# A change to a kernel

A Trainium2 kernel in raw Bass. Each change is traced through the code before it is run; then its result is given, and at the end why.

## The inputs

From the reference program:

~~~python
D_MODEL = 1024
BATCH = 1
SEQ = 128
DEPTH = 2
DEC_BATCH = 1
DEC_SEQ = 256
PAST_LEN = 128
GRID_W = 64
MIX_W = D_MODEL // 4
N_BRANCH = 4
MLSTM_HEADS = 4
MLSTM_DK = MIX_W // MLSTM_HEADS
MLSTM_DV = MIX_W // MLSTM_HEADS
NA_HEADS = 4
NA_HEAD_DIM = MIX_W // NA_HEADS
NA_WIN_R = 8
NA_WIN_C = 16
DIFF_HEADS = 4
DIFF_V_DIM = MIX_W // DIFF_HEADS
DIFF_QK_DIM = DIFF_V_DIM // 2
SSM_HEADS = 4
SSM_HEAD_DIM = MIX_W // SSM_HEADS
SSM_GROUPS = 2
SSM_STATE = 64
SSM_CONV_K = 5
SSM_CONV_CH = MIX_W + 2 * SSM_GROUPS * SSM_STATE
CHUNK = 64
Q_BLOCK = 128
N_EXPERTS = 16
EXPERT_FF = 1024
CAPACITY_FACTOR = 2
ROPE_BASE = 10000.0
EPS = 1e-6
SPLITS = (MIX_W, MIX_W, MIX_W, MIX_W, 4 * MLSTM_HEADS, MIX_W, MIX_W, MIX_W, MIX_W, MIX_W, MIX_W, MIX_W, SSM_CONV_CH, 2 * SSM_HEADS, N_BRANCH * D_MODEL)
IN_COLS = sum(SPLITS)
kernel_name = 'hybrid_diffusion_mlstm_na_diff_ssd_ec_step'
~~~

The reference program's inputs, by name, type and shape:

~~~text
x_prompt: float32 [1, 128, 1024]
x_sample: float32 [1, 256, 1024]
cache_na_k: float32 [1, 2, 128, 4, 64]
cache_na_v: float32 [1, 2, 128, 4, 64]
cache_diff_k: float32 [1, 2, 128, 4, 64]
cache_diff_v: float32 [1, 2, 128, 4, 64]
state_mlstm_C: float32 [1, 2, 2, 4, 64, 64]
state_mlstm_n: float32 [1, 2, 2, 4, 64]
state_mlstm_m: float32 [1, 2, 2, 4]
state_ssm: float32 [1, 2, 2, 4, 64, 64]
c: float32 [1, 1024]
c_ctx: float32 [1024]
norm1_w: float32 [2, 1024]
norm2_w: float32 [2, 1024]
w_ada: float32 [2, 1024, 6144]
b_ada: float32 [2, 6144]
w_in: float32 [2, 1024, 7448]
mlstm_gate_b: float32 [2, 2, 2, 4]
mlstm_norm_w: float32 [2, 256]
na_qnorm_w: float32 [2, 64]
na_knorm_w: float32 [2, 64]
na_rpb: float32 [2, 4, 15, 31]
diff_qnorm_w: float32 [2, 32]
diff_knorm_w: float32 [2, 32]
diff_lambda: float32 [2, 4, 32]
diff_norm_w: float32 [2, 64]
ssm_conv_w: float32 [2, 5, 512]
ssm_conv_b: float32 [2, 512]
ssm_dt_bias: float32 [2, 2, 4]
ssm_a_log: float32 [2, 2, 4]
ssm_d: float32 [2, 4]
ssm_norm_w: float32 [2, 256]
w_branch: float32 [2, 4, 256, 1024]
w_out: float32 [2, 1024, 1024]
w_router: float32 [2, 1024, 16]
w_gate: float32 [2, 16, 1024, 1024]
w_up: float32 [2, 16, 1024, 1024]
w_down: float32 [2, 16, 1024, 1024]
~~~

## The kernel

This version passes the check below. Parts that the changes do not touch are left out, as marked.

~~~python
import math
from contextlib import ExitStack
import numpy as np
import concourse.bass as bass
from concourse import mybir
F32 = mybir.dt.float32
F32R = mybir.dt.float32r
I32 = mybir.dt.int32
ALU = mybir.AluOpType
ACT = mybir.ActivationFunctionType
AX = mybir.AxisListType
D = 1024
KC = D // 128
L = 2
TT = 3
T = 128 * TT
NE = 16
IN_COLS = 7448
EPS = 1e-6
NEG = -1e30
RING = 4
# ... lines 22 to 43 left out
SEEN = ((((0, 0),), ((1, 128),), ((1, 256), (2, 384))), (((0, 0),), ((1, 128), (2, 256)), ((2, 384),)))
def constants():
# ... lines 46 to 68 left out
    qc = np.arange(128) % 64
    lo = np.clip(qc - 8, 0, 48)[:, None]
    kc = np.arange(64)[None, :]
    put("win", np.where((kc >= lo) & (kc < lo + 16), 0.0, NEG))
# ... lines 73 to 78 left out
    put("eps", EPS)
    put("mhalf", -0.5)
    return c
N_PROJ = 23
PROJ_TILES = ((C_MQ, 512, 4), (C_NQ, 512, 7), (C_XBC, 512, 11), (C_MV, 512, 14), (C_NV, 512, 17), (C_DK, 512, 20), (C_SZ, 256, 23))
JOB_SITES = (("xs", "g0"), ("nq", "g1"), ("na_in", "p0 g2"),
# ... lines 85 to 92 stand in the diff
JOBS = [({"g": "gate", "p": "part", "s": "sum"}[_w[0]], int(_w[1:])) for _part in JOB_ORDER for _w in _part.split()]
NJ = len(JOBS)
def _job_tiles():
    found = [("gate", 0, -1), ("gate", 1, -1), ("ada", 0, -1)]
    found += [("gate", i, JOBS.index(("gate", 4 * i - 5)) + 1) for i in range(2, 8)]
# ... lines 98 to 140 left out
Q_GATE, Q_BRANCH, Q_OUT, NQ = 26, 58, 66, 74
# ... lines 142 to 145 left out
        before = PROJ_TILES[i - 1][2] if i else 0
# ... lines 147 to 158 left out
    tiles = [t[:2] for t in JOB_TILES]
    for j in range(NJ):
        for _ in range(2):
# ... lines 162 to 188 left out
def trunk_program(nc, dr, outs):
    (y_prompt, y_sample, new_na_k, new_na_v, new_diff_k, new_diff_v, new_C, new_n, new_m, new_ssm) = outs
    with ExitStack() as ctx:
        def sb(name, shape):
            return ctx.enter_context(nc.sbuf_tensor(name, shape, F32))
        sem = {n: ctx.enter_context(nc.semaphore(n)) for n in SEMS}
        landed = [ctx.enter_context(nc.semaphore(f"landed{i}")) for i in range(SLOTS)]
        par_in = [ctx.enter_context(nc.semaphore(f"par_in{i}")) for i in range(3)]
        dve_step = ctx.enter_context(nc.semaphore("dve_step"))
        st_dma = {n: ctx.enter_context(nc.semaphore("st_" + n)) for n in ("k", "v", "C", "m", "ssm", "y")}
        spilled = [ctx.enter_context(nc.semaphore(f"spilled{i}")) for i in range(8)]
        gate_in = [ctx.enter_context(nc.semaphore(f"gate_in{i}")) for i in range(4)]
        x_store = nc.dram_tensor("x_store", (L, 128, KC * T), F32, kind="Internal").ap()
        spill = nc.dram_tensor("gates_spill", (L, 8, 128, 3, T), F32, kind="Internal").ap()
        PS = ctx.enter_context(nc.psum_tensor("banks", [128, 8, 512], F32))
# ... lines 204 to 210 left out
        def rounded(v):
            return bass.AP(as_fp32r[v.tensor.name], v.offset, v.ap)
# ... lines 213 to 229 left out
        def RP(name):
            o, w = ROW[name]
            return rowp[:, o:o + w]
# ... lines 233 to 250 left out
        V1 = t([TT, 4, 65])
        MO = t([TT, 256])
        NAQK = t([TT, 512])
# ... lines 254 to 256 left out
        DQK = t([TT, 512])
# ... lines 258 to 260 left out
        QKT = t([4, T])
        XS = t([4, T])
        base_ctx = t.at[0]
        KRAW = t([2, 256])
# ... lines 265 to 267 left out
        t.at[0] = end_ctx
# ... lines 269 to 273 left out
        BM = t([2, 4, 256])
# ... lines 275 to 277 left out
        ED = t([4, 384])
        EDf = ED.rearrange("p a b -> p (a b)")
        XTM = t([TT, 256])
        C0 = t([2, 2, 130])
        H0 = t([256])
        ROWS = t([3, T])
        TM = t([3, T])
        KW = ROWS[:, 1:3, :].rearrange("p a b -> p (a b)")[:, 0:512].rearrange("p (a b c) -> p a b c", a=2, b=4)
        BTM = ROWS[:, 1:3, :].rearrange("p a b -> p (a b)")[:, 512:640]
        base_gates = t.at[0]
        GATES = t([8, T])
        end_mix = t.at[0]
        r = region(base_nv, base_nv + 2 * 768)
        XDT = r([2, TT, 4, 64])
        r = region(base_ctx, end_ctx)
        NUM = r([2 * TT, 4, 65])
        r = region(base_cw, end_cw)
        W1 = r([1536])
        W2 = r([1536])
        WX = work[:, base_cw:base_cw + 2304]
        r = region(base_pr, end_pr)
        PM = r([8, 512])
# ... lines 300 to 304 left out
        r.at[0] = 0
        MIX = r([8, T])
        TMPB = r([4, T])
        GT = [WX[:, 0:1152], WX[:, 1152:2304], r([1152]), r([1152])]
        GT = [v.rearrange("p (a b) -> p a b", a=3) for v in GT]
        RSTD = W2[:, 0:T]
        QF = QKT.rearrange("p a b -> p (a b)")
        CN_OUT = QF[:, 0:520].rearrange("p (a b c) -> p a b c", a=2, b=4)
        SS_OUT = QF[:, 520:1032].rearrange("p (a b) -> p a b", a=8)
        WSMH = GATES[:, 0:1, :].rearrange("p a b -> p (a b)")[:, 0:192].rearrange("p (a b) -> p a b", a=KC)
        GRAW = GATES[:, 1, :]
# ... lines 316 to 322 stand in the diff
        H2M = m([TT, D])
        H2MH = m([TT, D])
        SEL = m([TT, NE, 32])
        SELG = m([TT, NE, 32])
# ... lines 327 to 373 left out
        WS = st([16])
        EMT = st([TT, 8])
        SS = st([TT * 24])
        RS = st([TT * 24])
# ... lines 378 to 393 left out
        def over(ap, axis, n):
            v = ap.unsqueeze(axis)
            shape = list(v.shape)
            shape[axis] = n
            return v.broadcast_to(shape)
# ... lines 399 to 433 left out
        def _(sp):
            def load(key, w, c0=0, width=512):
                slot = LANDING[key][0]
                rows = w.shape[0] // 128
                dst = ring[:, slot, 0:rows * width].rearrange("p (k n) -> p k n", n=width)
# ... lines 439 to 447 left out
            def load_rows(l, i):
# ... lines 449 to 458 left out
                dst = ring[:, slot, :] if slot < RING else (SLOT4 if slot == 4 else SLOT6)
# ... lines 460 to 474 left out
            for l in range(L):
# ... lines 476 to 491 left out
                for h in range(4):
                    for qr in range(4):
                        off = l * 4 * 465 + h * 465 + (7 - qr) * 31 - 48
                        src = bass.AP(dr["rpb_rev"].tensor, off, [[1, 64], [31, 4], [1, 64]])
                        dst = BM[64 * (qr % 2):64 * (qr % 2) + 64, qr // 2, h, :].rearrange("p (a b) -> p a b", a=4)
# ... lines 497 to 519 left out
                    sp.wait_ge(sem["bp_evac"], 8 * (l + 1))
# ... lines 521 to 539 left out
                    sp.wait_ge(sem["bp_evac"], 8 * (l + 1))
# ... lines 541 to 553 left out
            for g in range(6):
                h, t = g // 3, g % 3
                dst = y_prompt[0] if t == 0 else y_sample[0, 128 * (t - 1):128 * t, :]
# ... lines 557 to 560 left out
        def _(pool):
# ... lines 562 to 597 left out
                pool.wait_ge(sem["st_evac"], 3 * l + 2)
# ... lines 599 to 602 left out
                pool.wait_ge(sem["st_evac"], 3 * l + 3)
# ... lines 604 to 607 left out
                    pool.wait_ge(sem["mix_ready"], 8 * l + dc + 1)
# ... lines 609 to 619 left out
        def _(pe):
# ... lines 621 to 665 left out
            for l in range(L):
# ... lines 667 to 736 left out
                def job():
                    j = jobs[0]
                    jobs[0] += 1
                    kind, i = JOBS[j]
                    if j >= 2:
                        pe.wait_ge(sem["job_evac"], NJ * l + j - 1)
                    else:
                        pe.wait_ge(sem["proj_evac"], N_PROJ * l + (19, N_PROJ)[j])
                    if kind == "sum":
                        pe.wait_ge(sem["job_evac"], NJ * l + JOBS.index(("part", i)) + 1)
                        mm = ada_sum(job_bank(j), MPL(i))
                    elif kind == "part":
                        mm = ada_partial(job_bank(j), tile(("mix", l, 7 + [t_[:2] for t_ in JOB_TILES].index(("ada", i)))))
                    else:
                        hi, lo_ = next_quarter()[0]
                        for k in range(KC):
                            mm = three_passes(PS[:, job_bank(j), 0:T], (hi[:, k, :], lo_[:, k, :]), h_in(k), k == 0, k == KC - 1)
                    mm.then_inc(sem["job_out"], 1)
# ... lines 755 to 771 left out
                def na_scores(u):
# ... lines 773 to 779 left out
                    if t == "p":
                        lo = 64 * h
                        for c in range(2):
                            mm = pe.matmul(PS[:, b, c * 128:(c + 1) * 128], NAT[lo:lo + 64, c, 0:128], NAT[lo:lo + 64, 2 + c, 0:128], start=True, stop=True)
                    else:
                        lo, c = 64 * (h % 2), h // 2
# ... lines 786 to 832 left out
                def df_scores(u):
# ... lines 834 to 838 left out
                    for mp in range(2):
                        b = 2 + 2 * (u % 2) + mp
                        lo, c = 32 * ((2 * h + mp) % 4), (2 * h + mp) // 4
# ... lines 842 to 857 left out
                def df_out(u):
                    pe.wait_ge(sem["dpt_evac"], 12 * l + u + 1)
                    if u:
                        pe.wait_ge(sem["do_evac"], 12 * l + u)
                    t, h = dunits[u]
                    vs = [DV[:, 0, h * 64:h * 64 + 64]] if t == 0 else [DV[:, 1, h * 64:h * 64 + 64], DV[:, 2, h * 64:h * 64 + 64], VC[:, 1, h * 64:h * 64 + 64]]
                    for c, v in enumerate(vs):
                        mm = pe.matmul(PS[:, 7, 0:64], PTS[:, u % 2, c * 128:(c + 1) * 128], v, start=(c == 0), stop=(c == len(vs) - 1))
                    mm.then_inc(sem["do_out"], 1)
                for i in range(12):
                    df_scores(i)
                    for _ in range(DF_JOBS[i]):
                        job()
                    if i >= 1:
                        df_turn(i - 1)
                    if i >= 2:
                        df_out(i - 2)
                def scan_scores(kT, qT):
                    pe.matmul(PS[:, 2, 0:128], kT(0), qT(0, 1), start=True, stop=True)
                    pe.matmul(PS[:, 2, 128:384], kT(1), qT(1, 3), start=True, stop=True)
                    pe.matmul(PS[:, 3, 0:256], kT(2), qT(1, 3), start=True, stop=True).then_inc(sem["sT_out"], 1)
                def decay_row(kind, c):
                    h, d = c // 2, c % 2
                    if c >= 4:
                        pe.wait_ge(sem["e_ready"], 16 * l + 8 * kind + c - 3)
# ... lines 883 to 916 stand in the diff
                    mm.then_inc(sem["num_out"], 1)
                pe.wait_ge(sem["num_evac"], 9 * l + 4)
                for c in range(2):
# ... lines 920 to 965 stand in the diff
                pe.wait_ge(sem["num_evac"], 9 * (l + 1))
                for g in range(6):
                    t, half = g // 2, g % 2
                    srcs = (MO, NAQK) if half == 0 else (DQK, SZ)
# ... lines 970 to 972 left out
                job()
                pe.wait_ge(sem["brt_evac"], 6 * (l + 1))
                pe.wait_ge(sem["brt_lo"], 6 * (l + 1))
                for dc in range(8):
                    if dc == 1:
                        pe.wait_ge(sem["job_evac"], NJ * (l + 1))
                    if dc >= 2:
                        pe.wait_ge(sem["bp_evac"], 8 * l + dc - 1)
# ... lines 981 to 988 left out
                for dcs in ((0, 1), (2,), (3,), (4,), (5,), (6,), (7,)):
                    w = {dc: next_quarter()[0] for dc in dcs}
                    if dcs[0] in (0, 2):
                        pe.wait_ge(sem["bp_evac"], 8 * l + 7 + dcs[0] // 2)
# ... lines 993 to 1154 left out
        def _(act):
            def copy(dst, src, scale=1.0):
                return act.activation(dst, src, ACT.Copy, scale=scale)
# ... lines 1158 to 1193 left out
            for l in range(L):
                split = [0]
                def high_parts(until):
                    while split[0] < until:
                        q = split[0]
                        split[0] += 1
                        for i in tiles_begun(q):
                            slot, v = LANDING[("mix", l, i)]
                            act.wait_ge(landed[slot], v)
                        if q >= 4:
                            name, v = quarter_end(l, q - 4)
                            act.wait_ge(sem[name], v)
                        elif l:
                            act.wait_ge(sem["yd_out"], NE * l)
                        else:
                            act.wait_ge(sem["ada_part"], EARLY)
                        for w, hi in quarter(q):
                            ins = copy(rounded(hi), w)
                        ins.then_inc(sem["hi_ready"], 1)
# ... lines 1213 to 1263 left out
                act.activation(LAM[:, 0:2], LAM[:, 0:2], ACT.Exp).then_inc(sem["tm_exp"], 1)
                act.wait_ge(sem["ntr_out"], 4 * l + 1)
                copy(KCT, PS[:, 6, :].rearrange("p (a b) -> p a b", a=4)).then_inc(sem["ntr_evac"], 1)
                jobs = [0]
                def take_job(split=True):
                    j = jobs[0]
                    jobs[0] += 1
                    kind, i = JOBS[j]
                    act.wait_ge(sem["job_out"], NJ * l + j + 1)
                    if kind == "part":
                        ins = copy(MPL(i), PS[:, job_bank(j), :].rearrange("p (a b) -> p a b", a=2))
                    elif kind == "sum":
                        ins = copy(mod[:, 4 * (EARLY + i):4 * (EARLY + i) + 4, :], PS[:, job_bank(j), 0:8].rearrange("p (a b) -> p a b", a=4))
                    else:
                        if 8 <= i:
                            act.wait_ge(spilled[i % 8], 16 * (SPILLED // 8 * l + i // 8))
                        ins = act.activation(GATES[:, i % 8, :], PS[:, job_bank(j), 0:T], ACT.Tanh, scale=0.5)
                    ins.then_inc(sem["job_evac"], 1)
                    if j and JOBS[j - 1][0] == "gate" and JOBS[j - 1][1] < SPILLED:
                        g = JOBS[j - 1][1]
                        act.wait_ge(sem["job_evac"], NJ * l + j)
                        act.dma_start(spill[l, g % 8, :, g // 8, :], GATES[:, g % 8, :]).then_inc(spilled[g % 8], 16)
                    if split:
                        high_parts(AHEAD[j])
# ... lines 1288 to 1291 left out
                copy(BTM, PS[:, 5, 256:384]).then_inc(sem["xtr_evac"], 1)
                take_job()
                for i, b in enumerate((7, 4, 5)):
                    act.wait_ge(sem["ntr_out"], 4 * l + i + 2)
                    copy(NAT[:, :, i * 128:(i + 1) * 128], PS[:, b, :].rearrange("p (a b) -> p a b", a=4)).then_inc(sem["ntr_evac"], 1)
# ... lines 1297 to 1307 left out
                def na_turned(u):
                    act.wait_ge(sem["pt_out"], 10 * l + u + 1)
                    w = 256 if u < 2 else 384
                    copy(PTS[:, u % 2, 0:w], PS[:, 4 + u % 2, 0:w]).then_inc(sem["pt_evac"], 1)
# ... lines 1312 to 1321 left out
                for t in range(TT):
                    act.wait_ge(sem["dtr_out"], 3 * l + t + 1)
                    copy(NAT[:, :, t * 128:(t + 1) * 128], PS[:, 2 + t, :].rearrange("p (a b) -> p a b", a=4)).then_inc(sem["dtr_evac"], 1)
                def df_exp(u):
                    act.wait_ge(sem["d_max"], 12 * l + u + 1)
                    w = 128 if u < 4 else 384
                    for mp in range(2):
                        ins = act.activation(ED[:, 2 * (u % 2) + mp, 0:w], PS[:, 2 + 2 * (u % 2) + mp, 0:w], ACT.Exp,
                                             scale=32 ** -0.5, bias=DMX[:, u % 2, mp:mp + 1], accum_out=DSUM[:, u % 2, mp:mp + 1])
                    ins.then_inc(sem["d_exp"], 1)
                def df_turned(u):
                    act.wait_ge(sem["dpt_out"], 12 * l + u + 1)
                    w = 128 if u < 4 else 384
                    copy(PTS[:, u % 2, 0:w], PS[:, 6, 0:w]).then_inc(sem["dpt_evac"], 1)
                for i in range(13):
                    if i < 12:
                        df_exp(i)
                        for _ in range(DF_JOBS[i]):
                            take_job(False)
# ... lines 1341 to 1368 stand in the diff
                    act.wait_ge(sem["brt_out"], 6 * l + g + 1)
                    copy(rounded(BRT[:, 4 * half:4 * half + 4, t * 128:(t + 1) * 128]), PS[:, 2 + g, :].rearrange("p (a b) -> p a b", a=4)).then_inc(sem["brt_evac"], 1)
# ... lines 1371 to 1387 stand in the diff
                    act.wait_ge(sem["x1_ready"], 8 * l + k + 1)
                    squares(k)
                root(l, 1)
                if l < L - 1:
                    ada_early(l + 1, 0)
                modulate(l, 1)
                for t in range(TT):
                    act.wait_ge(sem["rt_max"], l + 1)
                    ins = act.activation(AFF[:, t, :], PS[:, 7, 16 * t:16 * t + 16], ACT.Exp, bias=RMX[:, t:t + 1], accum_out=RSUM[:, t:t + 1])
                ins.then_inc(sem["rt_exp"], 1)
                for g in range(6):
                    t, half = g // 2, g % 2
                    act.wait_ge(sem["h2t_out"], 6 * l + g + 1)
                    copy(rounded(H2MH[:, t, 512 * half:512 * half + 512]), PS[:, g, :])
                    copy(H2M[:, t, 512 * half:512 * half + 512], PS[:, g, :]).then_inc(sem["h2t_evac"], 1)
                if l < L - 1:
                    ada_early(l + 1, 2)
                for half in range(2):
                    act.wait_ge(sem["xf_out"], 2 * l + half + 1)
                    copy(XF[0:64, half, :], PS[0:64, half, :])
                    copy(XF[64:128, half, :], PS[0:64, 2 + half, :]).then_inc(sem["xf_evac"], 1)
# ... lines 1409 to 1420 left out
                def down_side(e):
# ... lines 1422 to 1425 left out
                    copy(HTT[:, e % 2, :, :], PS[:, 4, :].rearrange("p (a b) -> p a b", a=4)).then_inc(sem["ht_evac"], 1)
                def take_y(e):
# ... lines 1428 to 1435 left out
                    copy(YP[o:o + 32, eb, 512:1024], PS[96:128, b, :]).then_inc(sem["yd_evac"], 1)
                tanh_a(0)
                for q in range(16):
                    act.wait_ge(sem["xg_out"], 18 * l + 2 + q + 1)
                    copy(XG[:, q // 2, 2:NE, q % 2, :], PS[:, 4 + q % 4, 0:448].rearrange("p (a b) -> p a b", b=32)).then_inc(sem["xg_evac"], 1)
# ... lines 1441 to 1458 left out
            for g in range(6):
                h, t = g // 3, g % 3
                act.wait_ge(sem["yt_out"], g + 1)
                copy(YOUT[:, t, 512 * h:512 * h + 512], PS[:, (4, 5, 7, 0, 1, 2)[g], :]).then_inc(sem["yt_evac"], 1)
        @block.vector
        def _(dve):
            steps = [0]
            def step():
                steps[0] += 1
                return steps[0]
            TTo, TS, STT = dve.tensor_tensor, dve.tensor_scalar, dve.scalar_tensor_tensor
            def inverse_root(a, b, scratch):
                x, y, w_ = SS[:, a:b], RS[:, a:b], scratch[:, 0:b - a]
                TS(y.bitcast(I32), x.bitcast(I32), 1, None, ALU.logical_shift_right).then_inc(dve_step, 1)
                dve.wait_ge(dve_step, step())
                TS(y.bitcast(I32), y.bitcast(I32), -1, 0x5F3759DF, ALU.mult, ALU.add).then_inc(dve_step, 1)
                dve.wait_ge(dve_step, step())
                for _ in range(3):
                    STT(w_, y, -0.5, x, ALU.mult, ALU.mult).then_inc(dve_step, 1)
                    dve.wait_ge(dve_step, step())
                    TTo(w_, w_, y, ALU.mult).then_inc(dve_step, 1)
                    dve.wait_ge(dve_step, step())
                    STT(y, w_, 1.5, y, ALU.add, ALU.mult).then_inc(dve_step, 1)
                    dve.wait_ge(dve_step, step())
# ... lines 1483 to 1492 left out
            for l in range(L):
                lam_init = 0.8 - 0.6 * math.exp(-0.3 * l)
# ... lines 1495 to 1642 left out
                for t in range(2):
                    x4 = DQK[:, 1 + t, :].rearrange("p (g c) -> p g c", c=32)
                    cos = over(K("cos")[:, 32 * t:32 * t + 32], 1, 16)
                    TTo(W1[:, 512 * t:512 * t + 512].rearrange("p (g c) -> p g c", c=32), x4, cos, ALU.mult).then_inc(dve_step, 1)
# ... lines 1647 to 1658 left out
                TS(LAM[:, 3:4], LAM[:, 2:3], -lam_init, None, ALU.add).then_inc(sem["dfn_ready"], 1)
                dve.wait_ge(sem["dfn_ready"], l + 1)
                na_s = 64 ** -0.5
                def na_in(u):
# ... lines 1663 to 1666 left out
                    if u < 2:
                        TS(ED[:, 2 + i, 0:256], PS[:, 2 + i, 0:256], na_s, None, ALU.mult).then_inc(dve_step, 1)
# ... lines 1669 to 1671 left out
                    else:
                        t, h = (u - 2) // 4, (u - 2) % 4
                        TS(ED[:, 2 + i, 256:384], PS[:, 2 + i, 256:384], na_s, None, ALU.mult)
                        STT(ED[:, 2 + i, 0:256], PS[:, 2 + i, 0:256], na_s, BM[:, t, h, :], ALU.mult, ALU.add).then_inc(dve_step, 1)
                        dve.wait_ge(dve_step, step())
                        dve.tensor_reduce(SMX[:, i, 0:1], ED[:, 2 + i, :], AX.X, ALU.max, negate=True).then_inc(sem["s_read"], 1)
# ... lines 1678 to 1696 left out
                def df_max(u):
# ... lines 1698 to 1701 left out
                    dve.tensor_reduce(SMX[:, i, :], PS[:, 2 + 2 * i:4 + 2 * i, 0:w], AX.X, ALU.max, negate=True).then_inc(dve_step, 1)
                    dve.wait_ge(dve_step, step())
                    TS(DMX[:, i, :], SMX[:, i, :], 32 ** -0.5, None, ALU.mult).then_inc(sem["d_max"], 1)
                def df_mix(u):
# ... lines 1706 to 1712 left out
                    STT(ED[:, 2 * i, 0:w], ED[:, 2 * i + 1, 0:w], DREC[:, i, 1:2], ED[:, 2 * i, 0:w], ALU.mult, ALU.add).then_inc(sem["d_ready"], 1)
                def df_take(u):
                    dve.wait_ge(sem["do_out"], 12 * l + u + 1)
                    t, h = u // 4, u % 4
                    dve.tensor_copy(DQK[:, t, h * 64:h * 64 + 64], PS[:, 7, 0:64]).then_inc(sem["do_evac"], 1)
# ... lines 1718 to 1724 left out
                def head_norm(src, n, c, scale, eps, power, lo):
                    w_ = W2[:, 0:n * c].rearrange("p (a b) -> p a b", a=n)
                    TTo(w_, src, src, ALU.mult).then_inc(dve_step, 1)
                    dve.wait_ge(dve_step, step())
                    dve.tensor_reduce(SS[:, 0:n], w_, AX.X, ALU.add).then_inc(dve_step, 1)
                    dve.wait_ge(dve_step, step())
# ... lines 1731 to 1748 stand in the diff
                        k = 16 * l + 8 * kind + c
                        dve.wait_ge(sem["row_out"], k + 1)
                        if c >= 2:
                            dve.wait_ge(sem["pm_ready"], k - 1)
                        row = PS[:, 4 + c % 4, :]
                        e = EDf[:, 512 * (c % 2):512 * (c % 2) + 512]
                        bias = [tmn[:, t, d, kind, h:h + 1] for t in range(TT)]
                        M = K("mask")
                        STT(e[:, 0:128], row[:, 0:128], bias[0], M[:, 0:128] if d == 0 else M[:, 256:384], ALU.subtract, ALU.add)
                        if d == 0:
                            STT(e[:, 128:384], row[:, 128:384], bias[1], M[:, 0:256], ALU.subtract, ALU.add)
                            ins = STT(e[:, 384:512], row[:, 256:384], bias[2], M[:, 0:128], ALU.subtract, ALU.add)
                        else:
                            STT(e[:, 128:256], row[:, 128:256], bias[1], M[:, 256:384], ALU.subtract, ALU.add)
                            ins = STT(e[:, 256:512], row[:, 128:384], bias[2], M[:, 128:384], ALU.subtract, ALU.add)
                        ins.then_inc(sem["e_ready"], 1)
                    def scored(c):
                        h, d = c // 2, c % 2
                        k = 16 * l + 8 * kind + c
                        dve.wait_ge(sem["e_exp"], k + 1)
                        dve.wait_ge(sem["sT_out"], 6 * l + (h + 1 if kind == 0 else 5 + h // 2))
                        e = EDf[:, 512 * (c % 2):512 * (c % 2) + 512]
                        dve.tensor_copy(WS[:, 8 * kind + 4 * d + h:8 * kind + 4 * d + h + 1], e[:, 127:128] if d == 0 else e[:, 0:1])
                        if d == 0:
                            TTo(PM[:, c, 0:384], e[:, 0:384], PS[:, 2, 0:384], ALU.mult)
                            ins = TTo(PM[:, c, 384:512], e[:, 384:512], PS[:, 3, 128:256], ALU.mult)
                        else:
                            TTo(PM[:, c, 0:256], e[:, 0:256], PS[:, 2, 0:256], ALU.mult)
                            ins = TTo(PM[:, c, 256:512], e[:, 256:512], PS[:, 3, 0:256], ALU.mult)
                        ins.then_inc(sem["pm_ready"], 1)
                    exponent(0)
                    for c in range(1, 8):
                        exponent(c)
                        scored(c - 1)
                    scored(7)
                decays(0)
                for i, (t, d, b, bq) in enumerate(((0, 0, 2, None), (0, 1, 3, None), (1, 0, 4, 5), (1, 1, 6, 7), (2, 0, 2, 3), (2, 1, 4, 5))):
                    dve.wait_ge(sem["num_out"], 9 * l + i + 1)
                    dst = NUM[:, 2 * t + d, :, :]
                    src = PS[:, b, 0:260].rearrange("p (a b) -> p a b", a=4)
                    if bq is None:
                        ins = dve.tensor_copy(dst, src)
                    else:
                        qc = PS[:, bq, 0:260].rearrange("p (a b) -> p a b", a=4)
                        TTo(dst, qc, over(WPT[:, t, 4 * d:4 * d + 4], 2, 65), ALU.mult).then_inc(dve_step, 1)
                        dve.wait_ge(dve_step, step())
                        ins = TTo(dst, dst, src, ALU.add)
                    ins.then_inc(sem["num_evac"], 1)
                dve.wait_ge(sem["kt_out"], l + 1)
                for d in range(2):
                    ins = TTo(KW[:, d, :, :], PS[:, 6, 0:256].rearrange("p (a b) -> p a b", a=4), over(WS[:, 4 * d:4 * d + 4], 2, 64), ALU.mult)
                ins.then_inc(sem["kw_ready"], 1)
                dve.wait_ge(st_dma["v"], 32 * (l + 1))
                for d in range(2):
                    for t in range(TT):
# ... lines 1804 to 1809 stand in the diff
                STT(SS[:, 0:24], den, -1.0, den, ALU.mult, ALU.max).then_inc(dve_step, 1)
                dve.wait_ge(dve_step, step())
                TTo(SS[:, 0:24], SS[:, 0:24], emt, ALU.max).then_inc(dve_step, 1)
                dve.wait_ge(dve_step, step())
                dve.reciprocal(SS[:, 0:24], SS[:, 0:24]).then_inc(dve_step, 1)
                dve.wait_ge(dve_step, step())
                hn = W2.rearrange("p (a b) -> p a b", a=24)
                TTo(hn, NUM[:, :, :, 0:64].rearrange("p a b c -> p (a b) c"), over(SS[:, 0:24], 2, 64), ALU.mult).then_inc(dve_step, 1)
                dve.wait_ge(dve_step, step())
                hs = NUM.rearrange("p a b c -> p (a b c)")[:, 0:768].rearrange("p (a b) -> p a b", b=64)
                h2 = W2.rearrange("p (t d h c) -> p t d (h c)", t=TT, d=2, h=4)
# ... lines 1821 to 1823 left out
                head_norm(hs, 12, 64, 4.0 / 64, 4 * EPS, 4 * l + 3, 0)
                TTo(hs, hs, over(RS[:, 0:12], 2, 64), ALU.mult).then_inc(dve_step, 1)
                dve.wait_ge(dve_step, step())
                TTo(hs3, hs3, over(RP("mlstm_norm"), 1, TT), ALU.mult).then_inc(dve_step, 1)
                dve.wait_ge(dve_step, step())
# ... lines 1829 to 1844 stand in the diff
                        ins.then_inc(dve_step, 1)
                        dve.wait_ge(dve_step, step())
                        for d in range(2):
                            w_ = W2[:, 0:512].rearrange("p (g d c) -> p g d c", g=2, d=2)[:, :, d, :]
                            y3 = Y[:, t, :].rearrange("p (g c) -> p g c", g=2)
# ... lines 1850 to 1858 stand in the diff
                TTo(Y, Y, SZ[:, :, :], ALU.mult).then_inc(dve_step, 1)
                dve.wait_ge(dve_step, step())
                head_norm(Y, 3, 256, 1.0 / 256, 4 * EPS, 4 * (l + 1), 0)
                TTo(Y, Y, over(RS[:, 0:3], 2, 256), ALU.mult).then_inc(dve_step, 1)
                dve.wait_ge(dve_step, step())
                TTo(SZ[:, :, :], Y, over(RP("ssm_norm"), 1, TT), ALU.mult).then_inc(sem["br_ready"], 1)
                dve.wait_ge(sem["job_evac"], NJ * l + JOBS.index(("sum", 7)) + 1)
                TTo(mod[:, 16:48, :], mod[:, 16:48, :], over(CP("b_ada")[:, 16:48], 2, 2), ALU.add).then_inc(dve_step, 1)
                dve.wait_ge(dve_step, step())
                STT(amp[:, 1, :, :], mod[:, 32:40, :], 1.0, over(CP("norm2"), 2, 2), ALU.add, ALU.mult)
                TS(mod[:, 16:24, :], mod[:, 16:24, :], 0.5, None, ALU.mult)
                TS(mod[:, 40:48, :], mod[:, 40:48, :], 0.5, None, ALU.mult).then_inc(dve_step, 1)
                dve.wait_ge(dve_step, step())
                for g in range(6):
# ... lines 1873 to 1875 left out
                    TTo(rounded(BRTL[o]), PS[:, 2 + g, :].rearrange("p (a b) -> p a b", a=4), rounded(BRT[o]), ALU.subtract).then_inc(sem["brt_lo"], 1)
                dve.wait_ge(sem["brt_evac"], 6 * (l + 1))
                for name, k in (("k", 2), ("v", 2), ("C", 4), ("ssm", 1)):
                    dve.wait_ge(st_dma[name], 16 * k * (l + 1))
                dve.memset(TMPB[:, 0, 0:1], 0.0).then_inc(sem["tokens_free"], 1)
                dve.wait_ge(sem["tokens_free"], l + 1)
                for dc in range(8):
# ... lines 1883 to 1897 stand in the diff
                    dve.wait_ge(sem["wo_out"], 8 * l + dc + 1)
                    for g, (a, b) in enumerate(segs):
                        ins = STT(xT[:, dc, a:b], PS[:, 5 - dc % 4, a:b], mod[:, 16 + dc, g:g + 1], xT[:, dc, a:b], ALU.mult, ALU.add)
                    ins.then_inc(sem["x1_ready"], 1)
# ... lines 1902 to 1906 left out
                dve.tensor_reduce(RMX, PS[:, 7, 0:48].rearrange("p (a b) -> p a b", a=TT), AX.X, ALU.max, negate=True).then_inc(sem["rt_max"], 1)
# ... lines 1908 to 1910 left out
                TTo(AFF, AFF, over(RSUM, 2, NE), ALU.mult).then_inc(sem["aff_ready"], 1)
# ... lines 1912 to 1920 left out
                TS(MSK[0:NE, :], WK[0:NE, :], 0.0, None, ALU.is_lt).then_inc(dve_step, 1)
# ... lines 1922 to 1928 left out
                TS(POS, PS[:, 7, 0:48].rearrange("p (a b) -> p a b", a=TT), -1.0, None, ALU.add).then_inc(dve_step, 1)
                dve.wait_ge(dve_step, step())
                for t in range(TT):
                    TTo(rounded(SEL[:, t, :, :]), over(K("iota"), 1, NE), over(POS[:, t, :], 2, 32), ALU.is_equal).then_inc(sem["sel_ready"], 1)
# ... lines 1933 to 1945 left out
                for e in range(NE):
# ... lines 1947 to 1955 left out
                    STT(SA, TH, 1.0, PS[:, 2 * (e % 2), :], ALU.add, ALU.mult).then_inc(dve_step, 1)
# ... lines 1957 to 2013 left out
~~~

## The check

Each version is built for the chip and then run in the instruction-level simulator with its race detector on. The run must end, and the outputs must be finite and agree with the reference within bounds. A version can fail by a data race, a semaphore race, a deadlock, NaN or inf, wrong values, a read of memory that it has not written, or a refusal by the build. The simulator fills memory that was never written with NaN and refuses most reads of bytes that still belong to an earlier tile. The race detector takes semaphore waits and drains, with what follows from them, as order. Queue order serves between TensorE's matmuls and transposes, except in the row-tile case below; on another engine it does not order a compute instruction's write after an earlier compute instruction's read, whatever the distance. It also counts as data races, when nothing orders them, two engines on one PSUM bank and 32-partition quadrant, reads included; two matmuls from different row tiles of one tiling mode into one bank and quadrant; and two Pool instructions in which different Q7 cores both read or both write the same 16 partitions, the cores being counted from each operand's start partition. A wait on an engine's compute instruction covers its earlier compute instructions. Most reads of SBUF or PSUM bytes last written under another tensor's name are refused, padding included.

## Change 1, to the kernel above

~~~diff
--- before.py
+++ after.py
@@ -85,8 +85,8 @@
              ("na", "s0"), ("na", "g3"), ("na", "p1"), ("na", "g4"), ("na", "s1"), ("na", "g5"), ("na", "p2"), ("na", "g6"), ("na", "s2"), ("na", "g7"),
              ("df", "g8"), ("df", "g9"), ("df", "g10"), ("df", "g11"), ("df", "g12"), ("df", "g13"),
              ("df", "g14"), ("df", "g15"), ("df", "g16"), ("df", "g17"), ("df", "g18"), ("df", "g19"),
-             ("scan0", "p3 g20 s3 g21 p4 s4 g22"), ("state0", "p5 g23"), ("scan1", "g24 s5 p6 g25 s6 g26 g27"), ("state1", "g28"),
-             ("tail", "p7 g29 s7 g30"), ("branch", "g31"))
+             ("scan0", "g20"), ("scan0", "p3"), ("scan0", "g21 s3"), ("scan0", "g22"), ("scan0", "p4 g23"),
+             ("state0", "s4 p5"), ("scan1", "g24"), ("scan1", "s5 g25"), ("state1", "p6 g26 s6"), ("tail", "g27 p7 g28 s7 g29 g30"), ("branch", "g31"))
 JOB_ORDER = tuple(_s[1] for _s in JOB_SITES)
 NA_JOBS = [len(_s[1].split()) for _s in JOB_SITES if _s[0] == "na"]
 DF_JOBS = [len(_s[1].split()) for _s in JOB_SITES if _s[0] == "df"]
@@ -316,7 +316,7 @@
         HH_IN = xT
         MIXH = work[:, base_qk:base_qk + KC * T].rearrange("p (a b) -> p a b", a=KC)
         def MPL(i):
-            return KRAW if i % 2 == 0 else NAQK[:, 1:3, 256:512]
+            return KRAW if i < 3 else NAQK[:, 1:3, 256:512]
         m = region(0, WORK)
         XG = m([KC, NE, 2, 32])
         base_sel = m.at[0]
@@ -883,34 +883,52 @@
                     r = 32 * kind + 64 * d + h
                     pe.matmul(PS[:, 4 + c % 4, 0:T], ident[:, r:r + 1].broadcast_to([128, 128]), ROWS[:, 0, :], start=True, stop=True)\
                         .then_inc(sem["row_out"], 1)
+                def scores(kind, i):
+                    if kind == 0:
+                        lo, ch = 64 * (i % 2), i // 2
+                        scan_scores(lambda s_: QKT[lo:lo + 64, 2 + ch, s_ * 128:(s_ + 1) * 128],
+                                    lambda a, b: QKT[lo:lo + 64, ch, a * 128:b * 128])
+                    else:
+                        lo = 64 * i
+                        scan_scores(lambda s_: XS[lo:lo + 64, 2, s_ * 128:(s_ + 1) * 128],
+                                    lambda a, b: XS[lo:lo + 64, 3, a * 128:b * 128])
+                def over_keys(dst, h, pairs, v):
+                    for i, (d, ks, off) in enumerate(pairs):
+                        mm = pe.matmul(dst, PM[:, 2 * h + d, off:off + 128], v(d, ks), start=(i == 0), stop=(i == len(pairs) - 1))
+                    return mm
                 df_turn(11)
                 df_out(10)
                 pe.wait_ge(sem["d_exp"], 12 * (l + 1))
-                for c in range(8):
-                    decay_row(0, c)
-                    if 1 <= c <= 6:
-                        job()
-                    if c == 1:
-                        df_out(11)
-                        pe.wait_ge(sem["do_evac"], 12 * (l + 1))
-                    if c % 2 == 0:
-                        h = c // 2
-                        lo, ch = 64 * (h % 2), h // 2
-                        if c:
-                            pe.wait_ge(sem["pm_ready"], 16 * l + c)
-                        scan_scores(lambda s_: QKT[lo:lo + 64, 2 + ch, s_ * 128:(s_ + 1) * 128],
-                                    lambda a, b: QKT[lo:lo + 64, ch, a * 128:b * 128])
+                decay_row(0, 0)
+                decay_row(0, 1)
+                scores(0, 0)
+                df_out(11)
+                pe.wait_ge(sem["do_evac"], 12 * (l + 1))
+                decay_row(0, 2)
+                decay_row(0, 3)
                 job()
-                def over_keys(dst, pairs, v):
-                    for i, (d, ks, off) in enumerate(pairs):
-                        mm = pe.matmul(dst, PM[:, 2 * h + d, off:off + 128], v(d, ks), start=(i == 0), stop=(i == len(pairs) - 1))
-                    return mm
+                job()
+                pe.wait_ge(sem["pm_ready"], 16 * l + 2)
+                scores(0, 1)
+                decay_row(0, 4)
+                decay_row(0, 5)
+                job()
+                job()
+                pe.wait_ge(sem["pm_ready"], 16 * l + 4)
+                scores(0, 2)
+                decay_row(0, 6)
+                decay_row(0, 7)
+                job()
+                pe.wait_ge(sem["pm_ready"], 16 * l + 6)
+                scores(0, 3)
+                job()
+                job()
                 pe.wait_ge(sem["pm_ready"], 16 * l + 8)
                 for i, (t, d, b, bq) in enumerate(((0, 0, 2, None), (0, 1, 3, None), (1, 0, 4, 5), (1, 1, 6, 7), (2, 0, 2, 3), (2, 1, 4, 5))):
                     if i >= 4:
                         pe.wait_ge(sem["num_evac"], 9 * l + i - 2)
                     for h in range(4):
-                        mm = over_keys(PS[:, b, 65 * h:65 * h + 65], [(d, ks, off) for ks, off in SEEN[d][t]], lambda _, ks: V1[:, ks, h, :])
+                        mm = over_keys(PS[:, b, 65 * h:65 * h + 65], h, [(d, ks, off) for ks, off in SEEN[d][t]], lambda _, ks: V1[:, ks, h, :])
                     if bq is not None:
                         for ch in range(2):
                             mm = pe.matmul(PS[:, bq, 130 * ch:130 * ch + 130], QKT[:, ch, t * 128:(t + 1) * 128], C0[:, ch, d, :], start=True, stop=True)
@@ -920,46 +938,52 @@
                     mm = pe.transpose(PS[:, 6, c * 128:(c + 1) * 128], QKT[:, 2 + c, 0:128], ident)
                 mm.then_inc(sem["kt_out"], 1)
                 job()
+                job()
                 pe.wait_ge(sem["kw_ready"], 2 * l + 1)
                 pe.wait_ge(sem["num_evac"], 9 * l + 5)
                 for d in range(2):
                     for h in range(4):
                         mm = pe.matmul(PS[0:64, 7 if d == 0 else 2, 65 * h:65 * h + 65], KW[:, d, h, :], V1[:, 0, h, :], start=True, stop=True)
                 mm.then_inc(sem["st_out"], 1)
+                pe.wait_ge(sem["num_evac"], 9 * l + 6)
+                decay_row(1, 0)
+                decay_row(1, 1)
+                decay_row(1, 2)
+                pe.wait_ge(sem["st_evac"], 3 * l + 2)
+                scores(1, 0)
+                decay_row(1, 3)
                 job()
-                pe.wait_ge(sem["st_evac"], 3 * l + 2)
-                pe.wait_ge(sem["num_evac"], 9 * l + 6)
-                for c in range(8):
-                    decay_row(1, c)
-                    if 1 <= c <= 6:
-                        job()
-                    if c % 4 == 0:
-                        lo = 64 * (c // 4)
-                        if c:
-                            pe.wait_ge(sem["pm_ready"], 16 * l + 8 + c)
-                        scan_scores(lambda s_: XS[lo:lo + 64, 2, s_ * 128:(s_ + 1) * 128],
-                                    lambda a, b: XS[lo:lo + 64, 3, a * 128:b * 128])
+                decay_row(1, 4)
+                decay_row(1, 5)
+                job()
+                job()
+                decay_row(1, 6)
+                decay_row(1, 7)
+                pe.wait_ge(sem["pm_ready"], 16 * l + 12)
+                scores(1, 1)
+                job()
+                job()
                 job()
                 pe.wait_ge(sem["pm_ready"], 16 * l + 16)
-                for t, b, bq in ((0, 2, None), (1, 3, (4, 5)), (2, 6, (7, 2))):
+                for t, b in ((0, 2), (1, 3), (2, 6)):
                     for h in range(4):
-                        mm = over_keys(PS[:, b, 64 * h:64 * h + 64], [(d, ks, off) for d in range(2) for ks, off in SEEN[d][t]],
+                        mm = over_keys(PS[:, b, 64 * h:64 * h + 64], h, [(d, ks, off) for d in range(2) for ks, off in SEEN[d][t]],
                                        lambda d, ks: XDT[:, d, ks, h, :])
-                    if bq is not None:
-                        for g in range(2):
-                            if t == 2 and g == 1:
-                                pe.wait_ge(sem["num_evac"], 9 * l + 7)
-                            mm = pe.matmul(PS[:, bq[g], 0:256], XS[64 * g:64 * g + 64, 3, t * 128:(t + 1) * 128], H0[64 * g:64 * g + 64, :], start=True, stop=True)
-                    mm.then_inc(sem["num_out"], 1)
-                job()
+                    if t == 0:
+                        mm.then_inc(sem["num_out"], 1)
+                for g, b in ((0, 4), (1, 7)):
+                    for t in (1, 2):
+                        o = 256 * (t - 1)
+                        mm = pe.matmul(PS[:, b, o:o + 256], XS[64 * g:64 * g + 64, 3, t * 128:(t + 1) * 128], H0[64 * g:64 * g + 64, :], start=True, stop=True)
+                        if g == 1:
+                            mm.then_inc(sem["num_out"], 1)
                 pe.wait_ge(sem["kw_ready"], 2 * l + 2)
-                pe.wait_ge(sem["num_evac"], 9 * l + 8)
                 for d in range(2):
                     for h in range(4):
                         c = 4 * d + h
-                        mm = pe.matmul(PS[0:64, 3, 64 * c:64 * c + 64], KW[:, d, h, :], BTM[:, 64 * (h // 2):64 * (h // 2) + 64], start=True, stop=True)
+                        mm = pe.matmul(PS[0:64, 5, 64 * c:64 * c + 64], KW[:, d, h, :], BTM[:, 64 * (h // 2):64 * (h // 2) + 64], start=True, stop=True)
                 mm.then_inc(sem["st_out"], 1)
-                for _ in range(4):
+                for _ in range(6):
                     job()
                 pe.wait_ge(sem["br_ready"], l + 1)
                 pe.wait_ge(sem["st_evac"], 3 * (l + 1))
@@ -1341,28 +1365,32 @@
                     if i >= 1:
                         df_turned(i - 1)
                     high_parts(AHEAD[jobs[0] - 1])
-                def combos(kind, taken):
-                    for _ in range(taken[0]):
+                def decayed(kind, c):
+                    act.wait_ge(sem["e_ready"], 16 * l + 8 * kind + c + 1)
+                    i = c % 2
+                    act.activation(EDf[:, 512 * i:512 * i + 512], EDf[:, 512 * i:512 * i + 512], ACT.Exp).then_inc(sem["e_exp"], 1)
+                for c in range(8):
+                    decayed(0, c)
+                    if c >= 2:
                         take_job()
-                    for c in range(8):
-                        act.wait_ge(sem["e_ready"], 16 * l + 8 * kind + c + 1)
-                        i = c % 2
-                        act.activation(EDf[:, 512 * i:512 * i + 512], EDf[:, 512 * i:512 * i + 512], ACT.Exp).then_inc(sem["e_exp"], 1)
-                        for _ in range(taken[c + 1]):
-                            take_job()
-                combos(0, (2, 0, 1, 1, 1, 1, 0, 1, 0))
+                take_job()
                 act.activation(W1[:, 0:768].rearrange("p (a b) -> p a b", a=TT), MO[:, :, :], ACT.Tanh, scale=0.5)
                 act.activation(W1[:, 768:1536].rearrange("p (a b) -> p a b", a=TT), SZ[:, :, :], ACT.Tanh, scale=0.5).then_inc(sem["tanh_out"], 1)
+                take_job()
                 take_job()
                 act.wait_ge(sem["st_out"], 2 * l + 1)
                 for d in range(2):
                     copy(CN_OUT[0:64, d, :, :], PS[0:64, 7 if d == 0 else 2, 0:260].rearrange("p (a b) -> p a b", a=4)).then_inc(sem["st_evac"], 1)
+                for c in range(8):
+                    decayed(1, c)
+                    if 2 <= c <= 4:
+                        take_job()
                 take_job()
-                combos(1, (2, 1, 1, 0, 1, 1, 0, 1, 0))
+                take_job()
                 take_job()
                 act.wait_ge(sem["st_out"], 2 * l + 2)
-                copy(SS_OUT[0:64, :, :], PS[0:64, 3, :].rearrange("p (a b) -> p a b", a=8)).then_inc(sem["st_evac"], 1)
-                for _ in range(4):
+                copy(SS_OUT[0:64, :, :], PS[0:64, 5, :].rearrange("p (a b) -> p a b", a=8)).then_inc(sem["st_evac"], 1)
+                for _ in range(6):
                     take_job()
                 for g in range(6):
                     t, half = g // 2, g % 2
@@ -1371,17 +1399,18 @@
                 take_job()
                 for slot in spilled:
                     act.wait_ge(slot, 16 * (SPILLED // 8) * (l + 1))
-                for dc in range(8):
+                for dc in range(4):
                     if dc == 0:
                         act.wait_ge(sem["br_ready"], l + 1)
                     if dc == 2:
                         act.wait_ge(sem["tokens_free"], l + 1)
-                    if dc >= 4:
-                        high_parts(Q_BRANCH + dc + 1)
-                        act.wait_ge(sem["mix_ready"], 8 * l + dc - 3)
                     act.dma_start(GT[dc % 4], spill[l, dc]).then_inc(gate_in[dc % 4], 16)
-                for dc in range(4, 8):
+                for dc in range(8):
                     high_parts(Q_BRANCH + dc + 5)
+                    act.wait_ge(sem["bp_evac"], 8 * l + dc + 1)
+                    copy(rounded(MIXH[:, dc, :]), MIX[:, dc, :]).then_inc(sem["mix_ready"], 1)
+                    if dc < 4:
+                        act.dma_start(GT[dc], spill[l, dc + 4]).then_inc(gate_in[dc], 16)
                 for k in range(KC):
                     if k < 4:
                         high_parts(Q_OUT + k + 5)
@@ -1731,18 +1760,6 @@
                     TS(SS[:, 0:n], SS[:, 0:n], scale, eps, ALU.mult, ALU.add).then_inc(dve_step, 1)
                     dve.wait_ge(dve_step, step())
                     inverse_root(0, n, W2[:, 1464:1536])
-                dve.wait_ge(sem["do_evac"], 12 * (l + 1))
-                dve.tensor_copy(W1[:, 0:768].rearrange("p (a b) -> p a b", a=TT), DQK[:, :, 0:256]).then_inc(dve_step, 1)
-                dve.wait_ge(dve_step, step())
-                o3 = W1[:, 0:768].rearrange("p (a b) -> p a b", b=64)
-                head_norm(o3, 12, 64, 1.0 / 64, EPS, 4 * l + 2, 0)
-                TTo(o3, o3, over(RS[:, 0:12], 2, 64), ALU.mult).then_inc(dve_step, 1)
-                dve.wait_ge(dve_step, step())
-                for t in range(TT):
-                    ins = STT(DQK[:, t, 0:256].rearrange("p (a b) -> p a b", a=4), W1[:, 256 * t:256 * t + 256].rearrange("p (a b) -> p a b", a=4), 1.0 - lam_init,
-                              over(RP("diff_norm"), 1, 4), ALU.mult, ALU.mult)
-                ins.then_inc(dve_step, 1)
-                dve.wait_ge(dve_step, step())
                 def decays(kind):
                     def exponent(c):
                         h, d = c // 2, c % 2
@@ -1804,6 +1821,11 @@
                         ins = TTo(XDT[:, d, t, :, :], XTM[:, t, :].rearrange("p (a b) -> p a b", a=4), over(DTM[:, t, 4 * d:4 * d + 4], 2, 64), ALU.mult)
                 ins.then_inc(dve_step, 1)
                 dve.wait_ge(dve_step, step())
+                decays(1)
+                dve.wait_ge(sem["pm_ready"], 16 * (l + 1))
+                for d in range(2):
+                    ins = TTo(KW[:, d, :, :], XDT[:, d, 0, :, :], over(WS[:, 8 + 4 * d:12 + 4 * d], 2, 64), ALU.mult)
+                ins.then_inc(sem["kw_ready"], 1)
                 dve.wait_ge(sem["num_evac"], 9 * l + 6)
                 den = NUM[:, :, :, 64:65].rearrange("p a b c -> p (a b c)")
                 emt = EMT.rearrange("p a b -> p (a b)")
@@ -1829,16 +1851,31 @@
                 dve.wait_ge(sem["tanh_out"], 1 + (l + 1))
                 STT(MO[:, :, :], W1[:, 0:768].rearrange("p (a b) -> p a b", a=TT), 1.0, hs3, ALU.add, ALU.mult).then_inc(dve_step, 1)
                 dve.wait_ge(dve_step, step())
-                decays(1)
+                dve.wait_ge(sem["do_evac"], 12 * (l + 1))
+                o4 = DQK[:, :, 0:256].rearrange("p t (h c) -> p t h c", h=4)
+                w4 = W2[:, 0:768].rearrange("p (t h c) -> p t h c", t=TT, h=4)
+                TTo(w4, o4, o4, ALU.mult).then_inc(dve_step, 1)
+                dve.wait_ge(dve_step, step())
+                dve.tensor_reduce(SS[:, 0:12], W2[:, 0:768].rearrange("p (a b) -> p a b", a=12), AX.X, ALU.add).then_inc(dve_step, 1)
+                dve.wait_ge(dve_step, step())
+                TS(SS[:, 0:12], SS[:, 0:12], 1.0 / 64, EPS, ALU.mult, ALU.add).then_inc(dve_step, 1)
+                dve.wait_ge(dve_step, step())
+                inverse_root(0, 12, W2[:, 1464:1536])
+                TTo(o4, o4, over(RS[:, 0:12].rearrange("p (t h) -> p t h", t=TT), 3, 64), ALU.mult).then_inc(dve_step, 1)
+                dve.wait_ge(dve_step, step())
+                for t in range(TT):
+                    ins = STT(o4[:, t, :, :], o4[:, t, :, :], 1.0 - lam_init, over(RP("diff_norm"), 1, 4), ALU.mult, ALU.mult)
+                ins.then_inc(dve_step, 1)
+                dve.wait_ge(dve_step, step())
                 Y = NUM.rearrange("p a b c -> p (a b c)")[:, 0:768].rearrange("p (t c) -> p t c", t=TT)
-                for t, b, bq in ((0, 2, None), (1, 3, (4, 5)), (2, 6, (7, 2))):
-                    dve.wait_ge(sem["num_out"], 9 * l + 7 + t)
+                for t, b, bq in ((0, 2, None), (1, 3, (4, 7)), (2, 6, (4, 7))):
+                    dve.wait_ge(sem["num_out"], 9 * l + (7, 9, 9)[t])
                     y4 = Y[:, t, :].rearrange("p (a b) -> p a b", a=4)
                     TTo(y4, XTM[:, t, :].rearrange("p (a b) -> p a b", a=4), over(RP("ssm_d"), 2, 64), ALU.mult).then_inc(dve_step, 1)
                     dve.wait_ge(dve_step, step())
                     if bq is not None:
                         for g in range(2):
-                            qc = PS[:, bq[g], 0:256].rearrange("p (a b c) -> p a b c", a=2, b=2)
+                            qc = PS[:, bq[g], 256 * (t - 1):256 * t].rearrange("p (a b c) -> p a b c", a=2, b=2)
                             for d in range(2):
                                 w_ = W2[:, 256 * g + 128 * d:256 * g + 128 * d + 128].rearrange("p (b c) -> p b c", b=2)
                                 ins = TTo(w_, qc[:, d, :, :], over(WPT[:, t, 8 + 4 * d + 2 * g:8 + 4 * d + 2 * g + 2], 2, 64), ALU.mult)
@@ -1850,9 +1887,6 @@
                             TTo(y3, y3, w_, ALU.add).then_inc(dve_step, 1)
                             dve.wait_ge(dve_step, step())
                     TTo(Y[:, t, :], Y[:, t, :], PS[:, b, 0:256], ALU.add).then_inc(sem["num_evac"], 1)
-                for d in range(2):
-                    ins = TTo(KW[:, d, :, :], XDT[:, d, 0, :, :], over(WS[:, 8 + 4 * d:12 + 4 * d], 2, 64), ALU.mult)
-                ins.then_inc(sem["kw_ready"], 1)
                 dve.wait_ge(sem["num_evac"], 9 * (l + 1))
                 STT(SZ[:, :, :], W1[:, 768:1536].rearrange("p (a b) -> p a b", a=TT), 1.0, SZ[:, :, :], ALU.add, ALU.mult).then_inc(dve_step, 1)
                 dve.wait_ge(dve_step, step())
@@ -1883,15 +1917,15 @@
                     dve.wait_ge(sem["bp_out"], 8 * l + dc + 1)
                     dve.wait_ge(gate_in[dc % 4], 16 * (2 * l + dc // 4 + 1))
                     b = 4 - 4 * (dc % 2)
-                    STT(TMPB[:, 0:3, :], GT[dc % 4], 1.0, PS[:, b:b + 3, 0:T], ALU.add, ALU.mult)
-                    STT(TMPB[:, 3, :], GATES[:, dc, :], 1.0, PS[:, b + 3, 0:T], ALU.add, ALU.mult).then_inc(sem["bp_evac"], 1)
+                    STT(PS[:, b:b + 2, 0:T], GT[dc % 4][:, 0:2, :], 1.0, PS[:, b:b + 2, 0:T], ALU.add, ALU.mult)
+                    STT(TMPB[:, 0, :], GT[dc % 4][:, 2, :], 1.0, PS[:, b + 2, 0:T], ALU.add, ALU.mult)
+                    STT(TMPB[:, 1, :], GATES[:, dc, :], 1.0, PS[:, b + 3, 0:T], ALU.add, ALU.mult).then_inc(dve_step, 1)
+                    dve.wait_ge(dve_step, step())
+                    TTo(PS[:, b, 0:T], PS[:, b, 0:T], TMPB[:, 0, :], ALU.add)
+                    TTo(TMPB[:, 1, :], PS[:, b + 1, 0:T], TMPB[:, 1, :], ALU.add).then_inc(dve_step, 1)
+                    dve.wait_ge(dve_step, step())
+                    TTo(MIX[:, dc, :], PS[:, b, 0:T], TMPB[:, 1, :], ALU.add).then_inc(sem["bp_evac"], 1)
                     dve.wait_ge(sem["bp_evac"], 8 * l + dc + 1)
-                    TTo(TMPB[:, 0:2, :], TMPB[:, 0:2, :], TMPB[:, 2:4, :], ALU.add).then_inc(dve_step, 1)
-                    dve.wait_ge(dve_step, step())
-                    TTo(MIX[:, dc, :], TMPB[:, 0, :], TMPB[:, 1, :], ALU.add).then_inc(dve_step, 1)
-                    dve.wait_ge(dve_step, step())
-                    dve.tensor_copy(rounded(MIXH[:, dc, :]), MIX[:, dc, :]).then_inc(sem["mix_ready"], 1)
-                    dve.wait_ge(sem["mix_ready"], 8 * l + dc + 1)
                 for dc in range(8):
                     if dc == 0:
                         dve.wait_ge(sem["x_moved"], 32 * (l + 1))
~~~

### Trace

**1. Hunks in order.**
- `JOB_SITES`: jobs after `g19` are reordered and moved between sites.
- `MPL`: partials 0 to 2 use `KRAW`, the rest `NAQK[:, 1:3, 256:512]`.
- PE: `scores` and an `over_keys` taking `h`; scan 0 and scan 1 are unrolled; the scan 1 outputs use banks 2, 3, 6, 4, 7 and state 1 uses bank 5.
- ACT: `decayed` replaces `combos`, the state 1 copy reads bank 5, and ACT now writes `MIXH` and increments `mix_ready`.
- DVE: the diff norm moves after the `MO` product and works in place in `DQK`; `decays(1)` and the second `KW` move ahead of the mLSTM norm; the `Y` loop reads new banks.
- DVE branch: products formed in place in PSUM, and `bp_evac` moved to the `MIX` write.

**2. Job counts.** scan0 lists g20, p3, g21, s3, g22, p4, g23: seven. PE calls 2+2+1+2 = 7; ACT takes one at each of c = 2..7 and one after, 7. state0 has 2: PE 2, ACT 2 after the tanh pair. scan1 has 3: PE 1+2, ACT c = 2, 3, 4. state1 has 3: PE 3; ACT three `take_job()` before `st_out`. tail has 6 and 6. The new lines still hold g20..g31, p3..p7 and s3..s7 once each. The counts agree.

**3. Does scan 0 deadlock?** PE job j waits until job j-2 is evacuated; a sum waits for its own part.
- First: rows 0 and 1, then scores 0, need only `d_exp`. `df_out(11)` follows, then rows 2 and 3, g20 and p3. `pm_ready` 2 needs `e_exp` 2, which ACT gives at c = 1 with no job before it.
- Middle: s3 needs p3's evacuation, taken after `decayed(0, 3)`. That needs `e_ready` 4, hence row 3 (issued) and `pm_ready` 2.
- Last: g23 needs g22, taken at c = 6; `e_ready` 7 needs row 6, already issued. `pm_ready` 8 needs `e_exp` 8, which precedes the take of p4.

No cycle appears in these lines.

**4. Scan 1 likewise.** `st_evac` 3l+2 comes from ACT after s4 and p5, both issued before `st_out`. g24 is taken at c = 2: `e_ready` 11 needs `pm_ready` 9, hence `sT_out` 6l+5, which PE gives before row 3. g25 needs g24 (c = 2). s6 needs p6, taken after c = 7; `decayed(1, 7)` needs row 7 and pm values that hang on scores(1, 1), issued before p6. This closes. The weight splits through `AHEAD`, `JOB_TILES` and `quarter_end` are in lines left out; they are derived from `JOBS`, but their waits cannot be checked here.

**5. Banks in the scans.** Row c >= 4 waits for `e_ready` c-3, the read of row c-4 in the same bank. Row (0, 2) in bank 6 follows `df_out(11)`, which waits for `dpt_evac` 12; row (0, 3) in bank 7 follows `do_evac` 12. Rows (1, 0..2) in 4, 5, 6 follow `num_evac` 9l+6 and `kw_ready`, the latter covering the kt read of bank 6. Row (1, 3) in bank 7 follows `st_evac` 3l+2, covering the CN copy. Scores of opposite row halves in banks 2 and 3 are separated by the `pm_ready` 2, 4, 6 and 12 waits. No conflict.

**6. Do the new scan 1 outputs collide?** `pm_ready` 16l+16 covers all reads of banks 2 to 7 by the exponents and scores. Bank 4 takes only rows 0-63 (g = 0) and bank 7 only rows 64-127 (g = 1), so two row tiles never share a bank. In bank 4 the two t values fill columns 0-255 and 256-511, each a single start matmul; the Trainium skill says `first_mm` clears bits, not data, so the first half survives. `num_out` rises at t = 0 (9l+7) and twice at g = 1, to 9l+9. DVE waits 7, 9, 9, so banks 3, 6, 4, 7 are complete before reading. State 1 goes to bank 5, read by ACT alone. The dropped `num_evac` waits guarded reuse of banks 2 and 3 that no longer occurs, and the transposes still wait for `num_evac` 9(l+1) and `st_evac` 3(l+1).

**7. The earlier second `KW`.** Can it overwrite a `KW` that PE still reads? `scored(0)` of kind 1 waits for `sT_out` 6l+5, which follows the state 0 matmuls on PE. The `WS` values and `XDT` are covered by `pm_ready` 16(l+1) and the step wait. `PM` of kind 0 is no longer read: DVE had waited for `num_out` 9l+6.

**8. `KRAW` and `NUM`.** `NUM` is laid from `base_ctx`, where `KRAW` begins, and now lives through scan 1. Could a partial destroy it? p3 and later go to `NAQK`, so only p0..p2, all in the attention phase, use `KRAW`; s2 precedes `num_out` on PE. In each buffer the next part's copy follows `job_out` of a part issued after the preceding sum: s3 before p4, s4 before p5, s5 before p6, s6 before p7. Closed.

**9. Diff norm moved.** Removing the old block also removes DVE's `do_evac` wait before `decays(0)`. `exponent(1)` writes `EDf` 512:1024, overlapping `ED[:, 2]` that `df_turn(11)` reads. Only DVE raises `do_evac`, so `df_take(11)`, which waits for `do_out` 12, was already issued before; that covers the turn. The in-place `o4` has three free dimensions; a skill page describes `tensor_tensor` as three 3-D patterns, with partitions carried separately. `RS` as [3, 4] broadcast to 64 matches `o4`. Each dependent step waits on `dve_step`. `W2` is free after the mLSTM work, and the normed `DQK` is read by PE only after `br_ready`.

**10. Branch arithmetic.** Each DVE instruction has one PSUM tensor input and fp32 output, so the Trainium skill's PSUM rule (a second PSUM input reads as zeros) is respected, including `TTo(MIX, PS[b], TMPB1)`. Products 0 and 1 remain in b and b+1, 2 and 3 go to `TMPB`; the sum is p0+p2+(p1+p3). Steps are separated by waits. PE reuses a bank pair at dc+2 after `bp_evac`, now raised after the last PSUM read. The first wo banks 5 and 4 wait for 7, bank 3 for 8.

**11. ACT as `MIXH` writer.** `bp_evac` dc+1 orders the `MIX` write before the copy, and DVE has already passed `tokens_free`, which covers stores from the underlying buffers. `mix_ready` has one incrementing engine. `GT[dc]` is reloaded after `bp_evac` dc+1, covering its reads; `gate_in` gets two increments per layer. DVE dc = 4 needs the reload issued at ACT dc = 0. `high_parts(Q_BRANCH + dc + 5)` reaches quarter 62 at dc = 0, needing the end of quarter 58, which PE dc = 0 can supply. At dc = 7 it reaches 69, needing 65. PE at dc = 4 needs 62, done at ACT dc = 0. No cycle. Pool's `mix_ready` wait inherits both writes.

**12. Forecast.** No fault follows from the printed lines. The riskiest new access is the earlier second `KW` write, closed by `scored(0)` waiting on `sT_out` 6l+5. The residual risk is the hidden tile-landing and split schedule under the new job order. A pass is expected.

Verdict before the run: it passes the check (chance of passing: 82 in 100).

### Result

The version passed the check. It also gave the right result on a Trainium2 chip.

## Why change 1 passed

A near version failed with a data race:

~~~text
PsumBankConflict: PSUM bank conflict (core 0): PE WRITE(banks) and the earlier PE WRITE(banks) both use PSUM bank 4, partitions 0-31, and nothing orders them: the earlier instruction is PE instruction #1718 and engine PE is only synchronized with PE instructions through #1669. PSUM collision: two Tensor Engine matmuls from different row tiles (stationary operands at SBUF partitions 0 and 64, tiling mode 64x128) write the same PSUM bank quadrant (partitions 0-127 and 0-127) without ordering. The PE array runs different row tiles of one tiling mode concurrently; on trn2 this is NRT error 1004 (PSUM_COLLISION) at 4 or more fp32 columns per matmul and silently wrong sums at 1-2 columns.
[cut]
~~~

From that version to this one (the hunks that bear on the fault; 2 others are left out):

~~~diff
--- before.py
+++ after.py
@@ -966,12 +966,16 @@
                 job()
                 pe.wait_ge(sem["pm_ready"], 16 * l + 16)
-                for t, b, bq in ((0, 2, None), (1, 3, 4), (2, 6, 7)):
+                for t, b in ((0, 2), (1, 3), (2, 6)):
                     for h in range(4):
                         mm = over_keys(PS[:, b, 64 * h:64 * h + 64], h, [(d, ks, off) for d in range(2) for ks, off in SEEN[d][t]],
                                        lambda d, ks: XDT[:, d, ks, h, :])
-                    if bq is not None:
-                        for g in range(2):
-                            mm = pe.matmul(PS[:, bq, 256 * g:256 * g + 256], XS[64 * g:64 * g + 64, 3, t * 128:(t + 1) * 128], H0[64 * g:64 * g + 64, :], start=True, stop=True)
-                    mm.then_inc(sem["num_out"], 1)
+                    if t == 0:
+                        mm.then_inc(sem["num_out"], 1)
+                for g, b in ((0, 4), (1, 7)):
+                    for t in (1, 2):
+                        o = 256 * (t - 1)
+                        mm = pe.matmul(PS[:, b, o:o + 256], XS[64 * g:64 * g + 64, 3, t * 128:(t + 1) * 128], H0[64 * g:64 * g + 64, :], start=True, stop=True)
+                        if g == 1:
+                            mm.then_inc(sem["num_out"], 1)
                 pe.wait_ge(sem["kw_ready"], 2 * l + 2)
                 for d in range(2):
~~~

The easiest place to break is the pair of scan 1 matmuls against `H0`. Their operands start at partition `64 * g` and span 64 partitions, so g = 0 and g = 1 are different row tiles of one tiling mode. The check's rule, restated by the message, is that two such matmuls may not write one PSUM bank and quadrant unordered; the Trainium skill's PSUM page says the same of row tiles.

The line that keeps it right is `for g, b in ((0, 4), (1, 7)):`. Bank 4 takes only g = 0 and bank 7 only g = 1; t selects the columns through `o = 256 * (t - 1)`, so matmuls sharing a bank share a row tile.

The near version had `(1, 3, 4), (2, 6, 7)` with `PS[:, bq, 256 * g:256 * g + 256]`: for t = 1, both row halves went to bank 4, in different columns, with no wait between. The message names bank 4, stationary operands at partitions 0 and 64, and tiling mode 64x128, which fits that t = 1 pair. Bank 7 had the same shape at t = 2; that pair is not in the printed part of the message.

DVE follows: `(7, 9, 9)[t]` waits for both g = 1 increments before reading `bq[g]`.

The trace in hindsight. The forecast was right. Step 6 decided it: "two row tiles never share a bank" is exactly what the near version broke, and `num_out` recounts to 9l+7, 9l+8, 9l+9.

Step 8 holds: `JOB_SITES` puts p0 at `na_in`, with p1 and p2 in `na`, and the later order is p3, s3, p4, s4, p5, s5, p6, s6, p7, so each part follows the sum before it. Step 10 is wrong in "a bank pair": `b = 4 - 4 * (dc % 2)` with `b` to `b + 3` in use makes it four banks, and the `bp_evac` wait it names covers all four. 

Steps 4 and 12 left the tile-landing and split schedule in omitted lines open; the pass settles it for this version. The riskiest access named in step 12 was `KW`, while the near run points at step 6.

To carry over. When matmuls with operands at partitions 0 and 64 are packed into shared PSUM banks, check that each bank receives only one row half between waits; disjoint columns do not separate row tiles.
